# A change to a kernel

A Trainium2 kernel in raw Bass. Each change is traced through the code before it is run; then its result is given, and at the end why.

## The inputs

From the reference program:

~~~python
D_MODEL = 1024
BATCH = 1
SEQ = 512
DEPTH = 1
CHUNK = 64
EPS = 1e-6
RWKV_HEAD = 64
RWKV_HEADS = 8
RWKV_WIDTH = RWKV_HEADS * RWKV_HEAD
DECAY_LORA = 64
ICLR_LORA = 64
GATE_LORA = 128
GN_EPS = 64e-5
MLSTM_HEADS = 4
MLSTM_DK = 64
MLSTM_DV = 128
MLSTM_QK = MLSTM_HEADS * MLSTM_DK
MLSTM_WIDTH = MLSTM_HEADS * MLSTM_DV
CONV_WIDTH = 4
GATE_SOFTCAP = 15.0
MIX_WIDTH = RWKV_WIDTH + MLSTM_WIDTH
RWKV_COLS = 3 * RWKV_WIDTH + DECAY_LORA + ICLR_LORA + GATE_LORA
MLSTM_COLS = 2 * MLSTM_QK + 2 * MLSTM_WIDTH + 2 * MLSTM_HEADS
IN_COLS = RWKV_COLS + MLSTM_COLS
N_GROUPS = 4
EXPERTS_PER_GROUP = 8
N_EXPERTS = N_GROUPS * EXPERTS_PER_GROUP
TOP_K = 2
D_EXPERT = 256
D_CONV = D_MODEL
CONV_WIDTH_2 = 31
SSM_EXPAND = 2
D_INNER = SSM_EXPAND * D_MODEL
HEAD_DIM = 64
N_SSM_HEADS = D_INNER // HEAD_DIM
D_STATE = 128
SSM_CONV_WIDTH = 4
D_XBC = D_INNER + 2 * N_GROUPS * D_STATE
D_FF = ((8 * D_MODEL // 3 + 255) // 256) * 256
NORM_EPS = 1e-6
LN_EPS = 1e-5
def setup_inputs(seed=0):
    out = dict(first_inputs(seed))
    for name, value in second_inputs(seed + 1).items():
        if name != "x":
            out[name + "_2"] = value
    return out
def setup_inputs(seed=0):
    import zlib
    import numpy as np
    out = dict(_drawn_inputs(seed))
    spreads = {}
    factors = {'ada_b': 4.462,
     'mix_norm_w': 7.935,
     'rwkv_w_up': 22.04,
     'rwkv_k_k': 200.0,
     'rwkv_k_a': 4.494,
     'rwkv_gn_w': 64.0,
     'rwkv_gn_b': 200.0,
     'mlstm_conv_b': 200.0,
     'mlstm_i_b': 64.0,
     'mlstm_hn_w': 64.0,
     'ffn_norm_w': 31.816,
     'moe_b_group': 64.0,
     'moe_b_router': 64.0,
     'b_ada_mix_2': 5.571,
     'conv_dw_b_2': 8.0,
     'conv_ln_w_2': 3.976,
     'conv_ln_b_2': 35.732,
     'ssm_conv_b_2': 8.0,
     'd_skip_2': 8.0,
     'ssm_norm_w_2': 3.068,
     'b_ada_ffn_2': 4.781,
     'rwkv_w0': 8.0,
     'mlstm_conv_w': 8.0,
     'mlstm_f_b': 8.0}
    for name, (base, spread) in spreads.items():
        noise = np.random.default_rng([zlib.crc32(name.encode()), seed]).standard_normal(out[name].shape)
        drawn = base * np.exp(spread * noise) if base else spread * noise
        out[name] = __import__('jax').numpy.asarray(drawn.astype(out[name].dtype))
    for name, factor in factors.items():
        out[name] = (out[name] * factor).astype(out[name].dtype)
    return out
~~~

## The kernel

This version passes the check below. Parts that the changes do not touch are left out, as marked.

~~~python
from contextlib import ExitStack
import numpy as np
import concourse.bass as bass
from concourse import mybir
ALU = mybir.AluOpType
ACT = mybir.ActivationFunctionType
F32 = mybir.dt.float32
F32R = mybir.dt.float32r
AX = mybir.AxisListType
P = 128
T = 512
D = 1024
# ... lines 13 to 15 left out
RING = 6
MORE = 18
UNIT = 8 * P
# ... lines 19 to 30 left out
MOE_FIRST = 34
MOE_UNITS = PAIRS * PAIR_UNITS
CAP_E = 64
NG = 4
EG = 8
# ... lines 36 to 53 left out
CONSTS = [
    ("ident", 128), ("ones", 128), ("head_ones", 128), ("strict64", 64), ("causal64", 64), ("eye64", 64), ("spare", 64),
    ("causal", 128), ("levels", 6 * 128), ("reset64", T), ("reset128", T),
# ... lines 57 to 59 left out
CON, NCON = {}, 0
for _name, _n in CONSTS:
    CON[_name] = NCON
# ... lines 63 to 74 left out
FIRST = 6
SH_M, SC_M, G_M, SH_F, SC_F, G_F = (8 * i for i in range(6))
SH_2, SC_2, G_2, SH_3, SC_3, G_3 = (48 + 8 * i for i in range(6))
GOES_ON = {
# ... lines 79 to 118 left out
    "later": ("x_landed", 32),
# ... lines 120 to 220 left out
class Steps:
    def __init__(self, engine, semaphore):
        self.engine, self.semaphore, self.count = engine, semaphore, 0
    def mark(self, instruction):
        instruction.then_inc(self.semaphore, 1)
        self.count += 1
    def wait(self):
        self.engine.wait_ge(self.semaphore, self.count)
def two_block_program(nc, x_d, w_d, mod_w_d, c_d, col_d, con_d, sma_d, lora_d, combine_d, h_d, y_d, table_d, x_kept_d, out_d):
    with ExitStack() as ctx:
# ... lines 231 to 237 left out
        def at_count(name, n):
            semaphore = S(name)
            while name in GOES_ON:
                name, before = GOES_ON[name]
                n = n + before
            return semaphore, n
# ... lines 244 to 247 left out
        def halves(name, over, offset, *shape):
            return nc.alloc_sbuf_tensor_at(name, [P, *shape], F32R, offset=base[over] + 4 * offset)
        ring = sb("ring", [P, RING, UNIT])
# ... lines 251 to 253 left out
        con = sb("con", [P, NCON])
# ... lines 255 to 265 left out
        AW = 29920
        arena = sb("arena", [P, AW])
        bank = [ctx.enter_context(nc.psum_tensor(f"bank{b}", [P, T], F32)) for b in range(8)]
        def area(offset, *shape):
            n = int(np.prod(shape))
            assert offset + n <= AW, (offset, n)
            v = arena[:, offset:offset + n]
            if len(shape) == 2:
                v = v.rearrange("p (a b) -> p a b", a=shape[0])
            if len(shape) == 3:
                v = v.rearrange("p (a b c) -> p a b c", a=shape[0], b=shape[1])
            return v
        def column(name, i=0, rows=P):
            return col[0:rows, COL[name] + i:COL[name] + i + 1]
        def constant(name, i=0, n=P, rows=P):
            return con[0:rows, CON[name] + i * n:CON[name] + i * n + n]
        def row_to_all(row, rows, lo=0):
            i = CON["ident"] + row
            return con[lo:lo + rows, i:i + 1].broadcast_to([rows, P])
        def row_to_half(row, rows):
            i = CON["ident"] + row
            return con[0:rows, i:i + 1].broadcast_to([rows, 64])
        ident, ones, head_ones = constant("ident"), constant("ones"), constant("head_ones")
        gates_w = sma[:, SMA["gates"]:SMA["gates"] + 64].rearrange("p (k n) -> p k n", k=8)
        router_w = sma[:, SMA["router"]:SMA["router"] + 288].rearrange("p (k n) -> p k n", k=8)
        dt_w = sma[:, SMA["dt"]:SMA["dt"] + 256].rearrange("p (k n) -> p k n", k=8)
        silu_c = late[:, 0, :]
        LATE_SLOTS = [(0, late[:, 1, :], 128), (1, late[:, 2, :], 256), ("_a", arena[:, 0:D], 0), ("_b", arena[:, D:2 * D], 0)]
        OUT_SLOTS = [(0, late[:, 1, :], 224), (1, late[:, 2, :], 352), ("_out", arena[:, 8192:8192 + D], 0)]
        lora_up, g_up = late[:, 1, 0:512], late[:, 1, 512:D]
        router_b = sma[:, SMA["router_b"]:SMA["router_b"] + 36]
        hi_ring_1 = [halves("hi_ring_1a", "arena", 23656, UNIT), halves("hi_ring_1b", "arena", 27752, UNIT)]
        hi_ring_2 = halves("hi_ring_2", "arena", AW - 2 * UNIT, 2, UNIT)
        SPLIT_1 = M_TILES + R_TILES + KD
        IN_UNITS = 14 * NG
        MIX_UNITS = IN_UNITS + 2 * KD
        MIX_FIRST = MOE_FIRST + MOE_UNITS
        FFN_FIRST = MIX_FIRST + MIX_UNITS + 4 * KD
        hi_start_2 = halves("hi_start_2", "arena", 22616, 2, UNIT)
# ... lines 305 to 310 stand in the diff
                return hi_ring_1[u % 2][:, :]
            if u < SPLIT_1:
# ... lines 313 to 318 stand in the diff
        first_w = area(6192, FIRST, UNIT)
        first_lo_r = halves("first_lo", "arena", 6192, FIRST, UNIT)
        first_hi_r = halves("first_hi", "arena", 13416, FIRST, UNIT)
        early_ones = area(6192 + FIRST * UNIT, P)
        def mod_column(i):
            return i if i >= MOD_EARLY else (SC_M if i % 2 == 0 else SH_M) + i // 2
        in_h_hi_r = halves("in_h_hi", "xT", 0, KD, T)
        gates_lo_r = halves("gates_lo", "sma", SMA["gates"], 8, 8)
        gates_hi_r = ctx.enter_context(nc.sbuf_tensor("gates_hi", [P, 8, 8], F32R))
        ring_r = halves("lo_ring", "ring", 0, RING, UNIT)
        hT_r = halves("h_lo", "hT", 0, KD, T)
        mix_h_hi_r = halves("mix_h_hi", "xT", 0, KD, T)
        dt_lo_r = halves("dt_lo", "sma", SMA["dt"], 8, 32)
        dt_hi_r = ctx.enter_context(nc.sbuf_tensor("dt_hi", [P, 8, 32], F32R))
        m_proj = area(0, M_TILES, TP)
        r_proj = area(6192, R_TILES, TP)
        q_k = area(13416, 4, T)
        v_tok = area(15464, TT, MH * P)
        k_tok = area(17512, TT, 256)
        q_head = area(18536, MH, T)
        q_inter = area(20584, MH, T)
        probs = area(22632, 2, MH * P)
        m_square, m_gain = area(15464, MH, T), area(20584, MH, T)
        gate_row = [area(24680 + T * i, T) for i in range(6)]
        m_state = area(28776, 2, 256)
        m_cols = area(29288, 2 * TT * MH)
        m_carry = area(29320, MH * TT)
        m_small = area(29336, 64)
        mod_ring = area(19560, MOD_RING, D)
        y_mlstm = area(2064, 4, T)
        def x_in(t, lo=0, n=T):
            return r_proj[:, t, PAD + lo:PAD + lo + n]
        at = {}
        def column_half(i):
            return con[:, CON["half_col"] + i:CON["half_col"] + i + 1]
        y_hi_r = halves("y_hi", "arena", 15464, KD, T)
        y_mlstm_r = halves("y_mlstm_lo", "arena", 2064, 4, T)
        y_rwkv_r = halves("y_rwkv_lo", "arena", 6192 + 4 * TP, RW, TP)[:, :, PAD:TP]
        decay = area(0, TT, MH * P)
# ... lines 358 to 619 left out
        def chains(k):
            first = 4 * (k // 2) + k % 2
            return first, first + 2
# ... lines 623 to 628 left out
        def pe_rwkv(pe, mm, flip, take, out_half):
# ... lines 630 to 718 left out
            pe.wait_ge(*at_count("unit_done", M_TILES + R_TILES))
# ... lines 720 to 725 left out
            def beside(s):
# ... lines 727 to 730 left out
                elif s >= 8:
# ... lines 732 to 952 left out
        def dve_rwkv(dve, steps, modulate, mod_bias, half_add):
# ... lines 954 to 1003 left out
            dve.wait_ge(*at_count("unit_done", M_TILES + R_TILES))
            for q in range(2 * TT):
                masked("ab", q, [ab[:, q, :]], "strict64")
# ... lines 1007 to 1012 left out
            eye = constant("eye64", 0, 64).rearrange("p (a t) -> p a t", a=1).broadcast_to([P, 8, 64])
# ... lines 1014 to 1082 left out
        def pool_rwkv(pool, steps, lower_out):
            for l in range(6):
                for k in range(4):
                    for x, q in enumerate(chains(k)):
                        if l == 0:
                            pool.wait_ge(*at_count("pairs", q + 1))
                        elif l == 1:
# ... lines 1090 to 1092 left out
                        pool.tensor_tensor(four(level_t[:, q, :]), four(ab[:, q, 0:256]),
                                           constant("levels", l, 64).rearrange("p (a t) -> p a t", a=1).broadcast_to([P, 4, 64]), ALU.mult).then_inc(S("level"), 1)
# ... lines 1095 to 1122 left out
        first, second = area(7656, TT, EG), area(7696, TT, EG)
# ... lines 1124 to 1140 left out
        more_ring = area(AW - MORE * UNIT, MORE, UNIT)
# ... lines 1142 to 1183 left out
        def pe_dense(pe, mm, weights):
# ... lines 1185 to 1188 left out
            def pair(p, turn, odd, first=False):
                if first:
# ... lines 1191 to 1193 left out
                for j in range(4):
                    w = [weights(turn, odd, 2 * j + e) for e in range(2)]
                    for kk in range(2):
                        k = 2 * j + kk
                        for e in range(2):
                            for x in range(4):
                                last = mm(bank[4 * e + x][:, :], w[e][:, kk * 512 + x * P:kk * 512 + x * P + P], hT[:, k, :], k == 0, k == KD - 1)
                            if kk:
                                last.then_inc(S("unit_done"), 1)
                w = [weights(turn, odd, 8 + i) for i in range(4)]
                pe.wait_ge(*at_count("moe_act", p * 4 + 4))
                for n in range(KD):
                    for i in range(4):
                        f, e = divmod(i, 2)
                        last = mm(bank[n][:, :], w[i][:, n * P:n * P + P], expert_act[:, e, f, :], i == 0, i == 3)
                        if n == KD - 1:
                            last.then_inc(S("unit_done"), 1)
# ... lines 1211 to 1213 left out
            with pe.Fori(0, PAIRS // 2 - 1) as i:
# ... lines 1215 to 1237 left out
        def act_dense(act):
# ... lines 1239 to 1244 left out
            def silu(p):
                act.wait_ge(*at_count("unit_done", p * PAIR_UNITS + (at["moe_units"] + 8)))
# ... lines 1247 to 1250 left out
            with act.Fori(1, PAIRS) as p:
                silu(p)
        def dve_moe(dve, steps):
# ... lines 1254 to 1280 left out
            first_max(first[:, :, :], chosen[:, :, :], m1, constant("rank8", 0, 8), EG)
            step(dve.scalar_tensor_tensor(ranked[:, :, :], first[:, :, :], -3.0e38, chosen[:, :, :], ALU.mult, ALU.add))
# ... lines 1283 to 1285 left out
            for o, within in zip(pick, (first, second)):
# ... lines 1287 to 1329 left out
        def dve_dense(dve, pick, w1, w2):
# ... lines 1331 to 1336 left out
            def pair(p, first):
# ... lines 1338 to 1346 left out
                if not first:
                    dve.wait_ge(*at_count("moe_add", p * KD))
                for n in range(KD):
                    if n < KD - 1:
                        dve.wait_ge(*at_count("down_done", p * 7 + (n + 1)))
                    else:
                        dve.wait_ge(*at_count("unit_done", p * PAIR_UNITS + (at["moe_units"] + PAIR_UNITS)))
                    if first:
# ... lines 1355 to 1358 left out
            with dve.Fori(1, PAIRS) as p:
# ... lines 1360 to 1385 left out
        def pool_dense(pool):
# ... lines 1387 to 1389 left out
            with pool.Fori(1, PAIRS) as p:
# ... lines 1391 to 1393 left out
        def pe_sparse(pe, mm, flip, weights):
            def turn_rows(p, par, landed, first=False):
                pe.wait_ge(*at_count(f"gathered{par}", landed))
                if not first:
# ... lines 1398 to 1402 left out
            def gate_up(p, par, turn):
                pe.wait_ge(*at_count("expert_in", p * 2 + 2))
                for j in range(4):
                    w = [weights(turn, par, 2 * j + e) for e in range(2)]
                    for kk in range(2):
                        k = 2 * j + kk
                        for e in range(2):
# ... lines 1410 to 1412 left out
                            if kk:
                                last.then_inc(S("unit_done"), 1)
            def down(p, par, turn, first=False):
# ... lines 1416 to 1421 left out
                for half in range(2):
                    if not first:
                        pe.wait_ge(*at_count("sparse_y", p * 2 + (half - 1)))
                    for i in range(4):
# ... lines 1426 to 1428 left out
                        if half:
                            last.then_inc(S("unit_done"), 1)
# ... lines 1431 to 1436 left out
            with pe.Fori(0, PAIRS // 2 - 1) as i:
# ... lines 1438 to 1450 left out
        def act_sparse(act):
# ... lines 1452 to 1455 left out
            def silu(p):
                act.wait_ge(*at_count("unit_done", p * PAIR_UNITS + (at["moe_units"] + 8)))
# ... lines 1458 to 1470 left out
            with act.Fori(0, PAIRS // 2 - 1) as i:
# ... lines 1472 to 1480 left out
        def dve_sparse(dve):
# ... lines 1482 to 1484 left out
            def weigh(p, par, stored):
                weight = table_w[:, 2 * p + 1:2 * p + 2] if isinstance(p, int) else table_w[:, bass.ds(p * 2 + 1, 1)]
                for half in range(2):
# ... lines 1488 to 1491 left out
                    else:
                        dve.wait_ge(*at_count("unit_done", p * PAIR_UNITS + (at["moe_units"] + PAIR_UNITS)))
# ... lines 1494 to 1499 left out
            with dve.Fori(0, PAIRS // 2 - 1) as i:
# ... lines 1501 to 1516 left out
                if p >= 2:
                    pool.wait_ge(*at_count("rows_turned", 2 * (p - 1)))
                pool.indirect_dma_start(out=rows_in[:, p % 2, :], out_offset=None, in_=h_d,
                                        in_offset=bass.IndirectOffsetOnAxis(ap=slot_table[:, 2 * p:2 * p + 1], axis=0)).then_inc(S(f"gathered{p % 2}"), 16)
            pool.wait_ge(*at_count("y_stored0", 16 * PAIRS // 2))
            pool.wait_ge(*at_count("y_stored1", 16 * PAIRS // 2))
            for tt in range(TT):
                for j in range(2):
                    r = 2 * TT + j * TT + tt
                    pool.indirect_dma_start(out=y_pick[:, 2 * tt + j, :], out_offset=None, in_=y_d,
                                            in_offset=bass.IndirectOffsetOnAxis(ap=rows_u[:, r:r + 1], axis=0)).then_inc(S(f"picked{tt}"), 16)
        SH = 8
        y_ssm = area(0, 16, T)
        conv_sig = area(8192, 2, T)
        conv_y = area(9280, KD, T)
        xbc_raw = area(13376, 6, TP)
        xbc_of = [area(16472, 6, T), late[:, :, :].rearrange("p a (b t) -> p (a b) t", t=T)]
        x_dt = area(19544, TT, 512)
        x_w = area(21592, 2, 512)
        b_tok2 = area(22616, TT, P)
        states = area(23128, TT - 1, 512)
        cb = area(24664, TT, P)
        seg = [area(25176, T), area(25688, T), area(8192, T), area(8704, T)]
        exp_acs = [rstd[:, 0, :], rstd[:, 1, :]]
        row_tmp, row_dt = rstd[:, 0, :], rstd[:, 1, :]
        row_dtw, row_acs = area(26200, T), area(26712, T)
        group_gain = area(26200, T)
        ssm_cols = area(27224, 3 * TT * NE)
        last_exp = area(27608, NE * TT)
        a_pos = area(27736, 1)
        last_rows = area(27740, NE * TT)
        ln_square = area(13376, KD, T)
        ln_gain = sma[:, 0:T]
        conv_y_r, conv_hi_r = halves("conv_lo", "arena", 9280, KD, T), halves("conv_hi", "arena", 13376, KD, T)
        y_ssm_r, ssm_hi_r = halves("y_ssm_lo", "arena", 0, 16, T), halves("y_ssm_hi", "arena", 9280, 16, T)
        merged_hi_r = halves("merged_hi", "arena", 23640, KD, T)
        M_HOMES = [("arena", 18496), ("arena", 19008), ("arena", 17472), ("arena", 17984),
                   ("con", CON["levels"]), ("con", CON["reset64"]), ("arena", 21592), ("arena", 22104)]
        merged = [(arena if over == "arena" else con)[:, lo:lo + T] for over, lo in M_HOMES]
        merged_r = [halves(f"merged_lo{n}", over, lo, T) for n, (over, lo) in enumerate(M_HOMES)]
        sig = [area(22616, T), area(19544, T)]
        LATER = float(2.0 ** 60)
        later_r = halves("later", "con", CON["levels"] + T, P)
        ident_r = halves("ident_r", "con", CON["levels"] + T + P, P)
        G_UNITS = 14
        X_ORDER = (4, 5, 0, 1, 2, 3)
        DT, DTW, ACS = range(3)
        def ssm_col(which, tt, g):
            c = (which * TT + tt) * NE + SH * g
            return ssm_cols[:, c:c + SH]
        def channel(g, i):
            return 4 * g + i if i < 4 else (16 if i == 4 else 20) + g
        def n_ssm_conv(g, r, tap):
            return 24 * g + 8 * (r // 2) + 2 * tap + r % 2 + 1
        def pe_mix2(pe, mm, flip, take, project, project_both, norm_add, rotation):
            h_tiles = [(mix_h_hi_r[:, k, :], hT_r[:, k, :]) for k in range(KD)]
            def unit_in(g, u):
                if u < 4:
                    i = u // 2
                    if u % 2 == 0:
                        project(("conv_a", g, i), ("conv_y", 2 * (g * TAPS + TAPS - 1) + i + 1), h_tiles, None, None, 6 + i)
                    else:
                        project(("conv_b", g, i), ("conv_gate", 2 * g + i + 1), h_tiles, None, None)
                elif u < 8:
                    project(("z", g, u - 4), ("z", 4 * g + u - 3), h_tiles, None, None)
                else:
                    project(("xbc", g, X_ORDER[u - 8]), ("xbc_raw", 6 * g + u - 7), h_tiles, None, None)
            def group_sum(g):
                out = take(("group_sum", g), ("group_mean", g + 1))
                for j in range(4):
                    pe.wait_ge(*at_count("group_square", 4 * g + j + 1))
                    last = mm(out[:, :], ones, xbc_of[g % 2][:, j, :], j == 0, j == 3)
                last.then_inc(S("group_sum_done"), 1)
            def b_and_c(g):
                b, c = xbc_of[g % 2][:, 4, :], xbc_of[g % 2][:, 5, :]
                out = take(("b_tok", g), ("b_tok", g + 1))
                pe.wait_ge(*at_count("xbc", 6 * g + 1))
                for tt in range(TT):
                    last = flip(out[:, tt * P:tt * P + P], b[:, tt * P:tt * P + P])
                last.then_inc(S("b_turned"), 1)
                out = take(("cb", g), ("cb", g + 1))
                pe.wait_ge(*at_count("xbc", 6 * g + 2))
                for tt in range(TT):
                    last = mm(out[:, tt * P:tt * P + P], b[:, tt * P:tt * P + P], c[:, tt * P:tt * P + P])
                last.then_inc(S("cb_done"), 1)
            def turn_x(g, tt):
# ... lines 1603 to 1612 left out
            def all_acs(g, j):
                for o in range(2):
# ... lines 1615 to 1617 left out
                    mm(out[:, :].rearrange("p (c t) -> p c t", c=TT), ident_r[:, :],
                       later_r[:, :].rearrange("p (a t) -> p a t", a=1).broadcast_to([P, TT, P]), False, True).then_inc(S("acs_done"), 1)
# ... lines 1620 to 1663 left out
            for g in range(NG - 1):
# ... lines 1665 to 1674 left out
                if g == 0:
                    pe.wait_ge(*at_count("ssm_cols", 2))
                    pe.wait_ge(*at_count("later", 2))
# ... lines 1678 to 1710 left out
            new_state(g, 0)
            turn_x(g, 1)
            out = take(("ln_var",), ("ln_log", 1))
            for k in range(KD):
                pe.wait_ge(*at_count("ln_square", k + 1))
                last = mm(out[:, :], ones, ln_square[:, k, :], k == 0, k == KD - 1)
            last.then_inc(S("ln_var_done"), 1)
            gate_conv(5)
            new_state(g, 1)
            turn_x(g, 2)
            gate_conv(6)
            new_state(g, 2)
            turn_x(g, 3)
            all_acs(g, 0)
            gate_conv(7)
            off(g, 0)
            all_acs(g, 1)
            for j in range(4):
                conv_out(j)
                diag(g, j)
                if j < 3:
                    off(g, j + 1)
                if j < 2:
                    all_acs(g, j + 2)
            conv_out(4)
            group_sum(g)
            for n in range(5, KD):
                conv_out(n)
            ssm_tiles = [(ssm_hi_r[:, k, :], y_ssm_r[:, k, :]) for k in range(16)]
            for n in range(KD):
                project(("g_ssm", n), ("sig", KD + n + 1), h_tiles, None, None)
                project(("ssm_out", n), ("merge_ssm", n + 1), ssm_tiles, "ssm_lo", list(range(1, 17)) if n == 0 else None)
            merged_tiles = [(merged_hi_r[:, k, :], merged_r[k][:, :]) for k in range(KD)]
            for n in range(KD):
                project(("w_out2", n), ("x_mix2", n + 1), merged_tiles, "merged_lo", list(range(1, KD + 1)) if n == 0 else None)
                if n == 0:
                    out = take(("norm_ffn2", "sum"), ("norm_ffn2_std", 1))
                else:
                    norm_add("norm_ffn2", out, n - 1)
# ... lines 1750 to 1756 stand in the diff
                    ready[0] += 1
            def after(*key):
                upper_through(at[("unit",) + key] + 1)
                act.wait_ge(*at_count("unit_done", at[("unit",) + key]))
            def gate_b(g, i):
                after("conv_b", g, i)
                if g:
                    act.wait_ge(*at_count("conv_u", 2 * (g - 1) + i + 1))
                if g >= 2:
                    act.wait_ge(*at_count("y_diag_done", SH * (g - 1)))
                act.activation(conv_sig[:, i, :], bank[at[("conv_b", g, i)]][:, :], ACT.Sigmoid).then_inc(S("conv_gate"), 1)
            def z_out(g, i):
                after("z", g, i)
                act.activation(y_ssm[:, 4 * g + i, :], bank[at[("z", g, i)]][:, :], ACT.Silu).then_inc(S("z"), 1)
            def raw_out(g, r):
                i = X_ORDER[r]
                after("xbc", g, i)
                if g:
                    act.wait_ge(*at_count("xbc_conv", n_ssm_conv(g - 1, r, 3)))
                elif r == 0:
                    act.wait_ge(*at_count("pads2", 1))
                act.activation(xbc_raw[:, i, PAD:TP], bank[at[("xbc", g, i)]][:, :], ACT.Copy).then_inc(S("xbc_raw"), 1)
            def xbc_silu(g, *turns):
                for r in turns:
                    i = X_ORDER[r]
                    x = xbc_of[g % 2][:, i, :]
                    act.wait_ge(*at_count("xbc_conv", n_ssm_conv(g, r, 3)))
                    act.activation(x, x, ACT.Silu, bias=column("ssm_conv_b_2", channel(g, i))).then_inc(S("xbc"), 1)
            def squares(g):
                for j in range(4):
                    act.wait_ge(*at_count("y_gated", 4 * g + j + 1))
                    act.activation(xbc_of[g % 2][:, j, :], y_ssm[:, 4 * g + j, :], ACT.Square).then_inc(S("group_square"), 1)
            def mean_out(g):
                act.wait_ge(*at_count("group_sum_done", g + 1))
                if g:
                    act.wait_ge(*at_count("y_ssm", 4 * g))
                act.activation(group_gain, bank[at[("group_sum", g)]][:, :], ACT.Identity, bias=column("eps_norm"), scale=1 / 512).then_inc(S("group_mean"), 1)
            def gain_out(g):
                act.wait_ge(*at_count("group_mean", g + 1))
# ... lines 1796 to 1820 left out
            upper_through(first + 1)
# ... lines 1822 to 1920 left out
            act.wait_ge(*at_count("unit_done", at[("unit", "conv_out", KD - 1)]))
# ... lines 1922 to 1929 left out
            for n in range(KD):
                act.wait_ge(*at_count("unit_done", at[("unit", "g_ssm", n)]))
# ... lines 1932 to 1940 left out
        def dve_mix2(dve, steps, modulate, mod_bias):
# ... lines 1942 to 1945 left out
            def gate_u(g):
                for i in range(2):
                    u = bank[at[("conv_a", g, i)]]
                    dve.wait_ge(*at_count("conv_gate", 2 * g + i + 1))
                    dve.wait_ge(*at_count("unit_done", at[("unit", "conv_a", g, i)]))
# ... lines 1951 to 1982 left out
            def x_out(g, tt):
# ... lines 1984 to 1992 left out
                elif g:
# ... lines 1994 to 2034 left out
            def merge_conv(n):
                dve.wait_ge(*at_count("sig", n + 1))
                dve.wait_ge(*at_count("unit_done", at[("unit", "conv_out", n)]))
                dve.tensor_tensor(merged[n], merged[n], bank[at[("conv_out", n)]][:, :], ALU.mult).then_inc(S("merge_conv"), 1)
            dve.memset(xbc_raw[:, :, 0:PAD], 0.0).then_inc(S("pads2"), 1)
            dve.tensor_scalar(later_r[:, :], constant("causal"), -LATER, LATER, ALU.mult, ALU.add).then_inc(S("later"), 1)
            dve.tensor_copy(ident_r[:, :], ident).then_inc(S("later"), 1)
# ... lines 2042 to 2137 left out
            for n in range(KD):
                dve.wait_ge(*at_count("sig", KD + n + 1))
                dve.wait_ge(*at_count("unit_done", at[("unit", "ssm_out", n)]))
# ... lines 2141 to 2154 left out
            for n in range(KD):
                dve.wait_ge(*at_count("unit_done", at[("unit", "w_out2", n)]))
# ... lines 2157 to 2160 left out
        ffn_act_r = halves("ffn_act_lo", "arena", 0, F_TILES, T)
        ffn_hi_r = halves("ffn_act_hi", "arena", 12288, F_TILES, T)
        ffn_h_hi_r = halves("ffn_h_hi", "arena", 23552, KD, T)
# ... lines 2164 to 2177 left out
        def act_ffn2(act, steps):
# ... lines 2179 to 2181 left out
            for n in range(F_TILES):
                act.wait_ge(*at_count("unit_done", at[("unit", "ffn_gate", n)]))
# ... lines 2184 to 2190 left out
        def dve_ffn2(dve, steps):
# ... lines 2192 to 2194 left out
            for n in range(F_TILES):
                dve.wait_ge(*at_count("ffn_silu", n + 1))
                dve.wait_ge(*at_count("unit_done", at[("unit", "ffn_up", n)]))
# ... lines 2198 to 2201 left out
            for n in range(KD):
                dve.wait_ge(*at_count("unit_done", at[("unit", "ffn_down", n)]))
# ... lines 2204 to 2207 left out
        def act_std(act, steps, name, eps="eps_norm", into=1):
            act.wait_ge(*at_count(name + "_sum", 1))
            steps.mark(act.activation(rstd[:, into, :], bank[at[(name, "sum")]][:, :], ACT.Ln, bias=column(eps), scale=1 / D))
            steps.wait()
            act.activation(rstd[:, into, :], rstd[:, into, :], ACT.Exp, scale=-0.5).then_inc(S(name + "_std"), 1)
        def act_shift(act, name, shift):
            for k in range(KD):
                act.wait_ge(*at_count(name + "_scaled", k + 1))
                act.activation(hT[:, k, :], hT[:, k, :], ACT.Identity, bias=mod[:, shift + k:shift + k + 1]).then_inc(S(name + "_h"), 1)
        def dve_norm(dve, steps, name, weight, scale, weight_2=None, between=None):
            if scale is not None:
                steps.mark(dve.scalar_tensor_tensor(gain[:, :], mod[:, scale:scale + KD], 1.0,
                                                    col[:, COL[weight]:COL[weight] + KD], ALU.add, ALU.mult))
                steps.wait()
            if weight_2 is not None:
                steps.mark(dve.tensor_tensor(gain[:, :], gain[:, :], col[:, COL[weight_2]:COL[weight_2] + KD], ALU.mult))
                steps.wait()
            dve.wait_ge(*at_count(name + "_std", 1))
            for k in range(KD):
                g = gain[:, k:k + 1] if scale is not None else column(weight, k)
                dve.scalar_tensor_tensor(hT[:, k, :], xT[:, k, :], g, rstd[:, 1, :], ALU.mult, ALU.mult).then_inc(
                    S(name + ("_scaled" if scale is not None else "_h")), 1)
                if between is not None and k:
                    between(k - 1)
            if between is not None:
                between(KD - 1)
        def act_shift_split(act, name, shift, upper_r):
            for k in range(KD):
                act.wait_ge(*at_count(name + "_scaled", k + 1))
                act.activation(upper_r[:, k, :], hT[:, k, :], ACT.Identity, bias=mod[:, shift + k:shift + k + 1]).then_inc(S(name + "_hi"), 1)
        def dve_lower(dve, name, shift, upper_r, k):
            dve.wait_ge(*at_count(name + "_hi", k + 1))
            dve.scalar_tensor_tensor(hT_r[:, k, :], hT[:, k, :], mod[:, shift + k:shift + k + 1], upper_r[:, k, :].bitcast(F32),
                                     ALU.add, ALU.subtract).then_inc(S(name + "_h"), 1)
        def n_landed(u):
            return 16 * ((u if u < MOE_FIRST else u - MOE_UNITS) // RING + 1)
        def act_upper(act, u):
            if u < FIRST:
                act.wait_ge(*at_count(f"landed{u}", 16))
# ... lines 2247 to 2253 stand in the diff
            def lower(u, done):
                pool.wait_ge(*at_count("split_hi", done))
                pool.tensor_tensor(ring_r[:, u % RING, :], ring[:, u % RING, :], hi_unit(u).bitcast(F32), ALU.subtract).then_inc(S("split"), 1)
            start = 0
            if first == FIRST:
                for j in range(RING):
                    lower(first + j, before + j + 1)
                    if j == 2:
                        pool.wait_ge(*at_count("unit_done", FIRST))
                        pool.memset(r_proj[:, :, 0:PAD], 0.0).then_inc(S("pads"), 1)
                split_gates(pool)
                start = 1
            if first == MIX_FIRST:
# ... lines 2267 to 2276 stand in the diff
                pool.wait_ge(*at_count(f"landed{u % RING}", landed))
                pool.wait_ge(*at_count("unit_done", used))
                hi, w = hi_unit(u), ring[:, u % RING, :]
                pool.tensor_tensor(hi, w, column("zero").broadcast_to([P, UNIT]), ALU.add).then_inc(S("split_hi"), 1)
                pool.wait_ge(*at_count("split_hi", done))
                pool.tensor_tensor(ring_r[:, u % RING, :], w, hi.bitcast(F32), ALU.subtract).then_inc(S("split"), 1)
            with pool.Fori(0, count // RING) as i:
                for j in range(RING):
                    u = first + j
                    split(u, i * 16 + n_landed(u), i * RING + (u + 1 - homes), i * RING + (before + j + 1))
            for j in range(count // RING * RING, count):
                u = first + j
                split(u, n_landed(u), u + 1 - homes, before + j + 1)
        def split_gates(pool):
            pool.wait_ge(*at_count("smalls_landed", 32))
            pool.tensor_tensor(gates_hi_r[:, :, :], gates_w, column("zero").rearrange("p (a b) -> p a b", a=1).broadcast_to([P, KD, 8]), ALU.add).then_inc(S("gates_hi"), 1)
            pool.wait_ge(*at_count("gates_hi", 1))
            pool.tensor_tensor(gates_lo_r[:, :, :], gates_w, gates_hi_r[:, :, :].bitcast(F32), ALU.subtract).then_inc(S("gates_lo"), 1)
        block = ctx.enter_context(nc.Block())
        @block.tensor
        def _(pe):
            unsplit = [FIRST]
            unit = [0]
            turn = [0]
            freed = [None] * 8
            def mm(out, lhsT, rhs, start=True, stop=True):
                return pe.matmul(out, lhsT, rhs, start=start, stop=stop, skip_group_check=True)
            def flip(out, x):
                return pe.matmul(out, x, ident, start=True, stop=True, is_transpose=True, skip_group_check=True)
            rotation = [8]
            def take(key, freed_by, b=None):
                if b is None:
                    b = turn[0] % rotation[0]
                    turn[0] = (b + 1) % rotation[0]
                if freed[b] is not None:
                    pe.wait_ge(*at_count(*freed[b]))
                freed[b] = freed_by
                at[key] = b
                return bank[b]
            def project_split(key, freed_by, rhs, ready, counts, b=None):
                out = None
                n = len(rhs)
                for u in range(-(-n // 8)):
# ... lines 2320 to 2325 left out
                    for k in range(min(8, n - 8 * u)):
                        i = 8 * u + k
                        if counts:
                            pe.wait_ge(*(at_count(ready, counts[i]) if isinstance(counts[i], int) else at_count(*counts[i])))
# ... lines 2330 to 2333 left out
                    last.then_inc(S("unit_done"), 1)
                at[("unit",) + key] = unit[0]
            def project_both(keys, rhs, ready, beside=None):
# ... lines 2337 to 2344 left out
                for k in range(KD):
                    pe.wait_ge(*at_count(ready, k + 1))
# ... lines 2347 to 2349 left out
                    for out, (w_hi, w_lo) in zip(outs, pairs):
# ... lines 2351 to 2353 left out
                        if k == KD - 1:
                            last.then_inc(S("unit_done"), 1)
# ... lines 2356 to 2364 left out
            def first_units():
                outs = [take(("m", u), ("m_proj", u + 1)) for u in range(FIRST)]
                for k in range(KD):
# ... lines 2368 to 2370 left out
                    for u in range(FIRST):
# ... lines 2372 to 2376 left out
                    for u in range(FIRST):
                        last = mm(outs[u][:, :], first_hi_r[:, u, w], lo, False, k == KD - 1)
                        if k == KD - 1:
                            last.then_inc(S("unit_done"), 1)
                for u in range(FIRST):
# ... lines 2382 to 2387 left out
            for t in range(FIRST, M_TILES):
# ... lines 2389 to 2419 left out
            def out_half(part, n):
# ... lines 2421 to 2426 left out
                for k in range(4):
                    if n == 0:
                        for count in ([(("y_lo", k + 1),)], [(("y_lo", 7), ("y_last", 2))])[part][0]:
                            pe.wait_ge(*at_count(*count))
# ... lines 2431 to 2434 left out
                if odd:
                    last.then_inc(S("unit_done"), 1)
# ... lines 2437 to 2460 left out
            unsplit[0] = unit[0] - (SPLIT_1 - FIRST)
# ... lines 2462 to 2466 left out
        def _(sp):
            def load_mod(i):
# ... lines 2469 to 2472 left out
                elif i < MOD_LATE:
                    slot, into = 1, late[:, 2, :]
                    sp.wait_ge(*at_count("mod_used", i))
                elif i < MOD_OUT:
# ... lines 2477 to 2483 left out
            def load_unit(u):
                if u >= 2 * RING:
                    sp.wait_ge(*at_count("unit_done", u - RING + 1))
                into = first_w[:, u, :] if u < FIRST else ring[:, u % RING, :]
# ... lines 2488 to 2493 left out
            for u in range(FIRST):
# ... lines 2495 to 2499 left out
            for u in range(FIRST, 2 * RING):
                load_unit(u)
            sp.dma_start(con[:, :], con_d).then_inc(S("consts_landed"), 16)
# ... lines 2503 to 2530 left out
            for y in range(RING):
                sp.wait_ge(*at_count("unit_done", MOE_FIRST + y - RING + 1))
                sp.dma_start(moe_slot(y), w_d[MOE_FIRST + y]).then_inc(S(f"moe_w{y // 2}"), 16)
            for y in range(RING, 2 * PAIR_UNITS):
                if y == RING:
                    sp.wait_ge(*at_count("unit_done", MOE_FIRST))
                sp.dma_start(moe_slot(y), w_d[MOE_FIRST + y]).then_inc(S(f"moe_w{y // 2}"), 16)
            with sp.Fori(1, PAIRS // 2) as i:
                for y in range(2 * PAIR_UNITS):
                    if y % 2 == 0:
                        sp.wait_ge(*at_count("unit_done", i * (2 * PAIR_UNITS) + (MOE_FIRST - 2 * PAIR_UNITS + y + 2)))
                    sp.dma_start(moe_slot(y), w_d[i * (2 * PAIR_UNITS) + (MOE_FIRST + y)]).then_inc(S(f"moe_w{y // 2}"), 16)
            def load_late(u):
                sp.wait_ge(*at_count("unit_done", u - RING + 1))
# ... lines 2545 to 2548 left out
            out_units = start + IN_UNITS
            assert start == MOE_FIRST + MOE_UNITS and out_units % RING == 0
            for u in range(start, start + RING):
                sp.wait_ge(*at_count("unit_done", u - 2 * PAIR_UNITS + 1))
# ... lines 2553 to 2556 left out
            with sp.Fori(0, (IN_UNITS - RING) // RING) as i:
                for j in range(RING):
                    u = start + RING + j
                    sp.wait_ge(*at_count("unit_done", i * RING + (u - RING + 1)))
                    sp.dma_start(ring[:, u % RING, :], w_d[i * RING + u]).then_inc(S(f"landed{u % RING}"), 16)
            for u in range(start + IN_UNITS // RING * RING, out_units):
# ... lines 2563 to 2576 left out
            with sp.Fori(out_units // RING + 9, rounds) as i:
                for u in range(RING):
                    sp.wait_ge(*at_count("unit_done", (i - 1) * RING + u + 1))
                    sp.dma_start(ring[:, u, :], w_d[i * RING + u]).then_inc(S(f"landed{u}"), 16)
            for u in range(total % RING):
                sp.wait_ge(*at_count("unit_done", (rounds - 1) * RING + u + 1))
# ... lines 2583 to 2588 left out
        def _(act):
# ... lines 2590 to 2600 left out
            for u in range(4, FIRST):
# ... lines 2602 to 2604 left out
            for u in range(FIRST, FIRST + 2):
                act_upper(act, u)
            act.wait_ge(*at_count("pads", 1))
            for t in range(M_TILES):
                if t >= FIRST:
                    act_upper(act, t + 2)
                act.wait_ge(*at_count("unit_done", at[("unit", "m", t)]))
                act.activation(m_proj[:, t, PAD:TP], bank[at[("m", t)]][:, :], ACT.Sigmoid if t >= 8 else ACT.Copy).then_inc(S("m_proj"), 1)
            act_mlstm_gates(act, steps)
            act.wait_ge(*at_count("pads", 2))
            def r_tile(t):
                if M_TILES + t + 2 < in_units:
                    act_upper(act, M_TILES + t + 2)
                act.wait_ge(*at_count("unit_done", at[("unit", "r", t)]))
                act.activation(x_in(t), bank[at[("r", t)]][:, :], ACT.Copy).then_inc(S("r_proj"), 1)
            r_tile(0)
            act_v_tok(act)
            r_tile(1)
            act_q_k(act)
            r_tile(2)
            act_gate_weights(act)
            r_tile(3)
            act_decay(act)
            r_tile(4)
            for tt in range(TT):
                r_tile(5 + tt)
                act_den_abs(act, tt)
            r_tile(9)
            act_head_squares(act)
            r_tile(10)
            act_head_gains(act, steps)
            for t in range(11, R_TILES):
                r_tile(t)
            def upper_out(j):
                if j == 0:
                    act.wait_ge(*at_count("mod_used", MOD_OUT))
                act_upper(act, OUT_FIRST + j)
            act_rwkv(act, steps, upper_out)
            for k in range(KD):
                if k in (2, 4):
                    upper_out(5 + k // 2)
                act.wait_ge(*at_count("x_mix", k + 1))
                act_square(act, "norm_ffn", k)
            act_std(act, steps, "norm_ffn")
            act_shift(act, "norm_ffn", SH_F)
# ... lines 2650 to 2656 stand in the diff
                act.activation(x_square[:, k, :], xT[:, k, :], ACT.Square).then_inc(S("norm_out_square"), 1)
            act_std(act, steps, "norm_mix2", "eps_square")
            act.wait_ge(*at_count("x_kept", 16 * KD))
            act_shift_split(act, "norm_mix2", SH_2, mix_h_hi_r)
            act_std(act, steps, "norm_out", into=0)
            act.wait_ge(*at_count("norm_out_std", 1))
            act.dma_start(x_kept_d[:, KD * T:], rstd[:, 0, :]).then_inc(S("kept_stored"), 16)
            act_mix2(act, steps)
            for k in range(KD):
                act.wait_ge(*at_count("x_mix2", k + 1))
                act_square(act, "norm_ffn2", k)
            act_std(act, steps, "norm_ffn2")
            act_shift_split(act, "norm_ffn2", SH_3, ffn_h_hi_r)
            act_ffn2(act, steps)
            for k in range(KD):
                act.wait_ge(*at_count("x_ffn2", k + 1))
                act_square(act, "norm_out2", k)
            act_std(act, steps, "norm_out2")
        @block.vector
        def _(dve):
            steps = Steps(dve, S("vector_step"))
            def modulate(lo, hi):
                for i in range(lo, hi):
                    if i < MOD_ARENA:
                        slot, landed, w = i % MOD_RING, 16 * (i // MOD_RING + 1), mod_ring[:, i % MOD_RING, :]
                    elif i < MOD_LATE:
                        slot, landed, w = 1, 16 * (MOD_ARENA // MOD_RING + i - MOD_ARENA + 1), late[:, 2, :]
                    elif i < MOD_OUT:
                        slot, w, before = LATE_SLOTS[(i - MOD_LATE) % 4]
                        landed = before + 16 * ((i - MOD_LATE) // 4 + 1)
                    else:
                        slot, w, before = OUT_SLOTS[(i - MOD_OUT) % 3]
                        landed = before + 16 * ((i - MOD_OUT) // 3 + 1)
                    dve.wait_ge(*at_count(f"mod_landed{slot}", landed))
                    if i in (0, 48, MOD_OUT):
                        dve.wait_ge(*at_count("silu_c", 1 + (0, 48, MOD_OUT).index(i)))
                    dve.scalar_tensor_tensor(w, w, 1.0, silu_c2 if 48 <= i < MOD_OUT else silu_c, ALU.mult, ALU.mult, accum_out=mod[:, mod_column(i):mod_column(i) + 1]).then_inc(S("mod_used"), 1)
            def mod_bias(lo, hi):
                dve.wait_ge(*at_count("mod_used", hi))
# ... lines 2696 to 2703 left out
            for u in range(FIRST):
# ... lines 2705 to 2752 left out
            def half_add(part, n):
# ... lines 2754 to 2758 left out
                else:
                    dve.wait_ge(*at_count("unit_done", at[("unit", "w_out", part, n)]))
# ... lines 2761 to 2781 left out
        def _(pool):
            pool.memset(m_proj[:, :, 0:PAD], 0.0).then_inc(S("pads"), 1)
            pool.memset(early_ones, 1.0).then_inc(S("ones"), 1)
            pool_lower(pool, FIRST, M_TILES + R_TILES - FIRST, FIRST)
# ... lines 2786 to 2788 left out
                pool.tensor_tensor(ring_r[:, u % RING, :], ring[:, u % RING, :], hi_unit(u).bitcast(F32), ALU.subtract).then_inc(S("split"), 1)
# ... lines 2790 to 2799 left out
            pool_split(pool, MIX_FIRST + MIX_UNITS, 4 * KD, SPLIT_1 + MIX_UNITS)
            pool.wait_ge(*at_count("mod_used", MODS))
            pool_split(pool, FFN_FIRST, at["splits"] - (FFN_FIRST - MIX_FIRST), SPLIT_1 + FFN_FIRST - MIX_FIRST, 3)
def _units(w, columns=None):
# ... lines 2804 to 2810 left out
    return t.reshape(n // P, P, units, UNIT).transpose(0, 2, 1, 3).reshape(-1, P, UNIT)
def weight_stream(a):
# ... lines 2813 to 2815 left out
    halves = _units(np.concatenate([w_out[512:], w_out[:512]])).reshape(4, 2, P, 2, 512)
    parts += [halves.transpose(3, 0, 2, 1, 4).reshape(KD, P, UNIT)]
    down = a["moe_w_down"][0].reshape(NE, 2, P, D)
    for p in range(PAIRS):
        gate_up = [np.concatenate([a["moe_w_gate"][0, e], a["moe_w_up"][0, e]], axis=1).reshape(4, 2, P, 512).transpose(0, 2, 1, 3).reshape(4, P, UNIT)
                   for e in (2 * p, 2 * p + 1)]
        parts += [np.stack(gate_up, axis=1).reshape(8, P, UNIT)]
# ... lines 2823 to 2846 left out
def column_array(a):
# ... lines 2848 to 2851 left out
    for name, _ in COLUMNS:
        if name == "d_skip_2":
            put(name, np.repeat(a[name][0], 64))
        elif name in ("mlstm_i_b", "mlstm_f_b"):
            out[:4, COL[name]] = a[name][0]
        elif name in ("dt_bias_2", "a_log_2"):
            out[:32, COL[name]] = a[name][0]
        elif name.startswith("eps") or name in ("one", "zero", "kk_floor", "kk_floor_off"):
# ... lines 2860 to 2864 left out
def const_array():
# ... lines 2866 to 2868 left out
    def put(name, v):
        out[:v.shape[0], CON[name]:CON[name] + v.shape[1]] = v
# ... lines 2871 to 2875 left out
    put("strict64", within < t64)
    put("causal64", within <= t64)
    put("eye64", within == t64)
    put("causal", s <= t)
    put("levels", np.concatenate([(within // (2 << l) == t64 // (2 << l)) & ((within >> l) % 2 == 0) & ((t64 >> l) % 2 == 1)
# ... lines 2881 to 2931 left out
~~~

## The check

Each version is built for the chip and then run in the instruction-level simulator with its race detector on. The run must end, and the outputs must be finite and agree with the reference within bounds. A version can fail by a data race, a semaphore race, a deadlock, NaN or inf, wrong values, a read of memory that it has not written, or a refusal by the build. The simulator fills memory that was never written with NaN and refuses most reads of bytes that still belong to an earlier tile.

## Change 1, to the kernel above

~~~diff
--- before.py
+++ after.py
@@ -305,6 +305,7 @@
         hi_late = halves("hi_late", "late", D, UNIT)
         hi_out = [hi_late, halves("hi_late_2", "late", 2 * D, UNIT)]
         OUT_FIRST = M_TILES + R_TILES
+        hi_in_2 = [hi_ring_2[:, 0, :], hi_ring_2[:, 1, :], halves("hi_con", "con", CON["levels"], UNIT)[:, :]]
         hi_ffn = [hi_late[:, :], hi_ring_2[:, FFN_FIRST % 2, :], hi_ring_2[:, 1 - FFN_FIRST % 2, :]]
         def hi_unit(u):
             if u < OUT_FIRST:
@@ -313,6 +314,8 @@
                 return hi_out[u % 2][:, :]
             if u < MIX_FIRST + 2:
                 return hi_start_2[:, u - MIX_FIRST, :]
+            if u < MIX_FIRST + IN_UNITS:
+                return hi_in_2[(u - MIX_FIRST) % 3]
             if u < FFN_FIRST:
                 return hi_ring_2[:, u % 2, :]
             return hi_ffn[(u - FFN_FIRST) % 3]
@@ -1750,7 +1753,7 @@
             norm_add("norm_ffn2", out, KD - 1)
         def act_mix2(act, steps):
             first = at["first_split"]
-            ready = [first + 4]
+            ready = [first + 5]
             def upper_through(u):
                 while ready[0] <= min(u, first + MIX_UNITS - 1):
                     act_upper(act, ready[0])
@@ -2247,7 +2250,9 @@
                 act.activation(first_hi_r[:, u, :], first_w[:, u, :], ACT.Copy).then_inc(S("split_hi"), 1)
                 return
             act.wait_ge(*at_count(f"landed{u % RING}", n_landed(u)))
-            if u >= MIX_FIRST + 4 or FIRST + 2 <= u < MIX_FIRST:
+            if MIX_FIRST + 5 <= u < MIX_FIRST + IN_UNITS:
+                act.wait_ge(*at_count("unit_done", u - 2))
+            elif u >= MIX_FIRST + IN_UNITS or FIRST + 2 <= u < MIX_FIRST:
                 act.wait_ge(*at_count("unit_done", u - 1))
             act.activation(hi_unit(u), ring[:, u % RING, :], ACT.Copy).then_inc(S("split_hi"), 1)
         def pool_lower(pool, first, count, before):
@@ -2267,10 +2272,11 @@
                 for j in range(RING):
                     lower(first + j, before + j + 1)
                 start = 1
-            with pool.Fori(start, count // RING) as i:
+            stop = (IN_UNITS if first == MIX_FIRST else count) // RING
+            with pool.Fori(start, stop) as i:
                 for j in range(RING):
                     lower(first + start * RING + j, i * RING + (before + j + 1))
-            for j in range(count // RING * RING, count):
+            for j in range(stop * RING, count):
                 lower(first + j, before + j + 1)
         def pool_split(pool, first, count, before, homes=2):
             def split(u, landed, used, done):
@@ -2650,7 +2656,7 @@
             act_moe(act, steps)
             act.preload_act_table_set(LN_EXP)
             act.wait_ge(*at_count("unit_done", MIX_FIRST))
-            for u in range(MIX_FIRST, MIX_FIRST + 4):
+            for u in range(MIX_FIRST, MIX_FIRST + 5):
                 act_upper(act, u)
             for k in range(KD):
                 act.wait_ge(*at_count("x_moe", k + 1))
~~~

### Trace

1. The diff, hunk by hunk.
 - H1 adds `hi_in_2`: the two halves of `hi_ring_2` (arena) and a new F32R view `hi_con` over `con`, starting at `CON["levels"]`, UNIT = 1024 words per partition.
 - H2 makes `hi_unit(u)` use `hi_in_2[(u - MIX_FIRST) % 3]` for MIX_FIRST+2 up to MIX_FIRST+IN_UNITS-1.
 - H3 moves `ready` in `act_mix2` from first+4 to first+5.
 - H4 changes the ScalarE wait on `unit_done` to u-2 for MIX_FIRST+5 up to MIX_FIRST+IN_UNITS-1. From MIX_FIRST+IN_UNITS on it stays u-1.
 - H5 stops the Pool `Fori` at IN_UNITS // RING when first is MIX_FIRST and unrolls the rest.
 - H6 has ScalarE split five units, not four, before the norm work.

2. Homes by number. IN_UNITS = 14*4 = 56. Write u as MIX_FIRST+d. d = 0, 1 use `hi_start_2`. d = 2 gives 2 % 3 = 2, so `hi_con`. d = 3 gives `hi_ring_2` 0, d = 4 gives `hi_ring_2` 1, d = 5 gives `hi_con`. A middle trip: d = 29 gives `hi_con`. Near the end: 53 gives `hi_con`, 54 gives half 0, 55 gives half 1.

3. Does reuse inside the three homes hold? ScalarE at d = 5 waits `unit_done` >= MIX_FIRST+3, which says units through d = 2 are finished. The previous tenant of `hi_con` is d = 2, so PE has finished with it. d = 6 waits MIX_FIRST+4, which covers d = 3. d = 29 waits MIX_FIRST+27, which covers d = 26. Pool's lower of each unit precedes PE's use of the lower half. The rotation is sound against its own tenants.

4. Does the seam to the two-home scheme hold? 34 is even, and the homes from d = 56 up to `FFN_FIRST` depend on u % 2. MOE_UNITS is PAIRS*PAIR_UNITS. With N_EXPERTS = 32, PAIRS = 16, so the total is even. d = 56 takes half 0, last used by d = 54, and waits `unit_done` >= MIX_FIRST+55, covering d = 54. d = 57 takes half 1 and waits MIX_FIRST+56, covering d = 55. This closes.

5. Does the Pool loop name the same addresses? The body is traced for u = first + start*RING + j, with start = 1, and repeats every 6 units. 6 % 3 = 0, so each trip has the same home. stop = 56 // 6 = 9, so trips 1..8 cover d = 6..53. The unrolled tail starts at j = 54 with its own `before + j + 1`. No unit is skipped or doubled. The call with first == FIRST keeps count // RING.

6. Can the deeper prefetch deadlock? `after(key)` asks for splits through unit index+2, since `at[("unit",)+key]` is index+1. For index n that is d = n+2, waiting `unit_done` >= MIX_FIRST+n, which is met before the unit itself finishes. That is no harder than the following wait for n+1. At the seam the wait is n+1, the same count. H6's unit d = 4 needs only `landed`, and the ring has six slots. `sp` loads `start .. start+RING` after old MoE counts. No cycle appears.

7. What else lives in `con` at those words? `CONSTS` gives "levels" 6*128 = 768 columns, then "reset64" 512. `hi_con` is levels+0 .. levels+1023: all of levels and the first 256 columns of reset64. The printed reader of "levels" as a mask is `pool_rwkv`, long before. But the second block has tenants of its own:
 - `later_r = halves("later", "con", CON["levels"] + T, P)`: levels+512..639.
 - `ident_r = halves("ident_r", "con", CON["levels"] + T + P, P)`: levels+640..767.
 - `M_HOMES` 4 and 5: levels+0..511 and reset64, which is levels+768..1279.
 All of these overlap `hi_con`.

8. When are `later_r` and `ident_r` live? VectorE writes them in `dve_mix2`, after `dve.memset(xbc_raw...)`: `dve.tensor_scalar(later_r...)` and `dve.tensor_copy(ident_r...)`, with no printed wait before them. PE reads them in every `all_acs`: `mm(out..., ident_r[:, :], later_r[:, :]...)`, after `pe.wait_ge(*at_count("later", 2))` in group 0 only. They are reused through the last group's `all_acs(g, j + 2)`, so they must keep their value across the whole mix.

9. Is the d = 2 tenant ordered with that VectorE write? ScalarE writes `hi_con` for d = 2 in the H6 loop, before `act_std(... "norm_mix2" ...)`. A VectorE norm waiting on that std would be after it, though the exact call order of VectorE is left out. PE then reads `hi_con` as a weight for unit d = 2, in the `conv_b` project of group 0, i = 0. PE starts once the `norm_mix2_h` counts are there, and VectorE goes on to the `later` writes with no wait on `unit_done`. Nothing printed makes VectorE wait for PE's unit 2. Engines have separate streams and are ordered only by semaphores, per the Trainium skill's big-picture page. PE's read of levels+512..767 and VectorE's write there are therefore unordered.

10. And the d = 5 tenant? ScalarE writes `hi_con` after `unit_done` >= MIX_FIRST+3. That wait comes from PE; no wait on "later" appears in `act_upper`. VectorE's writes of `later_r` and ScalarE's write for d = 5 touch the same bytes, with at most incidental ordering. Then d = 8, 11, ... 53 each rewrite the region. Besides `landed`, `act_upper` waits only for a PE unit three back, and no `acs_done` wait is printed in it. PE's `all_acs` for groups 0..2 lies among these units, reading what ScalarE may be overwriting.

11. Would the values survive if timing were kind? They would not: once d = 5 is split, `ident_r` holds 128 columns of a projection weight, and nothing rewrites it before `all_acs`. The decay mask would be a product of weights. That fault comes after the race of steps 9 and 10, which the detector meets at group 0.

12. `merged` homes 4 and 5 look later: gate_conv(5) stands in the last group, near or after the final in-unit. The exact lines are left out, so nothing is added from them.

13. Legality: `halves` already makes F32R views over "con", the ScalarE output is SBUF, and the 1024 words fit inside levels, reset64 and reset128. The build has no printed reason to refuse.

14. Weighing: the rotation, counts, seam and loop bounds hold. The new home does not, because it covers `later_r` and `ident_r`, live from the start of `dve_mix2` through the final `all_acs`. On every schedule there are accesses by ScalarE, VectorE and PE to the same bytes with no semaphore between them. The corrupted values (F, or even E) are a consequence met later. The forecast is that the race detector stops the run early in the second mix.

Verdict before the run: it fails with a data race (chance of passing: 3 in 100).

### Result

The version failed with a data race.

~~~text
RaceCondition: Single-core race (core 0)
WRITE(later_80) without proper synchronization with prior op READ(hi_con_55) which is Pool instruction #145, but this WRITE is only synchronized with Pool instructions through #104.
Prior Instruction I-15571 :  PL TensorTensor wait:S[split_hi]>=37 out=[dt.float32r@lo_ring_60_set:[[6144, 128], [1, 1024]]] in=[dt.float32@ring_set:[[6144, 128], [1, 1024]], dt.float32@hi_con_55_set:[[1024, 128], [1, 1024]]] op=AluOpType.subtract  update:S[split]++1
Current Instruction I-13665 : DVE TensorScalarPtr out=[dt.float32r@later_80_set:[[128, 128], [1, 128]]] in=[dt.float32@con_set+640:[[2642, 128], [1, 128]], -1152921504606847000, 1152921504606847000] op0=AluOpType.mult reverse0=False op1=AluOpType.add reverse1=False apply_transpose=False is_tensor_scalar_addr=False is_scalar_tensor_tensor=False is_tensor_tensor_scan=False negate_second_output=False  update:S[x_landed]++1
~~~

## Trying a fix

Steps 7 to 9 found this overlap. The message shows its Pool side: 34 + 2 + 1 = 37 makes `split_hi` >= 37 the lowering of unit d = 2, whose read of `hi_con` is unordered with VectorE's `later` write. The lasting constants need words outside `hi_con`, and `merged` home 5 can yield them.

~~~diff
--- before.py
+++ after.py
@@ -1555,11 +1555,11 @@
         merged_hi_r = halves("merged_hi", "arena", 23640, KD, T)
         M_HOMES = [("arena", 18496), ("arena", 19008), ("arena", 17472), ("arena", 17984),
-                   ("con", CON["levels"]), ("con", CON["reset64"]), ("arena", 21592), ("arena", 22104)]
+                   ("con", CON["levels"]), ("con", CON["levels"] + T), ("arena", 21592), ("arena", 22104)]
         merged = [(arena if over == "arena" else con)[:, lo:lo + T] for over, lo in M_HOMES]
         merged_r = [halves(f"merged_lo{n}", over, lo, T) for n, (over, lo) in enumerate(M_HOMES)]
         sig = [area(22616, T), area(19544, T)]
         LATER = float(2.0 ** 60)
-        later_r = halves("later", "con", CON["levels"] + T, P)
-        ident_r = halves("ident_r", "con", CON["levels"] + T + P, P)
+        later_r = halves("later", "con", CON["levels"] + UNIT, P)
+        ident_r = halves("ident_r", "con", CON["levels"] + UNIT + P, P)
         G_UNITS = 14
         X_ORDER = (4, 5, 0, 1, 2, 3)
~~~

The 1280 words of levels and reset64 now hold `hi_con` at 0..1023, `later_r` and `ident_r` at 1024..1279, so reset128 stays whole. The two `merged` homes lie inside `hi_con`, and the gate units that fill them likely follow unit d = 53, its last tenant. The new risk is a left-out reader of reset64 or levels late in the program. No count changes, so a pass is likely. Chance of passing: 86 in 100.

The patched version passed the check.

The run confirms that the separated columns pass; the patched version was not run on a chip. The patch cures the fault and keeps all of the change: third home, deeper lookahead and loop bounds. No wait is added. It leans on gate units following unit d = 53, since both `merged` homes now lie inside `hi_con`; the try guessed that order from left-out lines, and no run tested the changed `M_HOMES` line alone.

## Why change 1 failed

The rule comes from the code: a constant that must stay intact through the mix may share no bytes with a home that weight halves rotate through, and any other write to such a home's bytes must be ordered after the reads of the half that it replaces. Before change 1 no weight half lived in those columns during the second block, so VectorE's unguarded writes of `later_r` and `ident_r` were safe.

A chip would be harmed too. Engines are ordered only by semaphores (the Trainium skill's big-picture page), and units from `MIX_FIRST + 5` on rewrite both constants while `all_acs` still needs them (not run).

The trace in hindsight. Step 7 decided it by laying `hi_con` over `later_r` and `ident_r`; step 9 found the unordered VectorE write. Step 9 names PE's weight read as the other side, while the message names Pool's read in `lower`: same bytes, same missing order. Step 9 also misnames unit d = 2: by the printed `unit_in`, unit 2 of a group is `conv_a` with i = 1, not `conv_b` with i = 0, which changes nothing in the argument. Step 11 is false in "nothing rewrites it before `all_acs`". Units 8, 11 and on rewrite it, as step 10 says; what is missing is a restoring write. The result settles the doubt whether left-out VectorE lines order the `later` write: they do not cover Pool #145. The second fault, corrupted `ident_r` and `later_r`, was never reached by the failing run, and the patched version removes its ground by moving both constants. Placing `all_acs` of groups 0 to 2 among the units rested partly on left-out lines, as did the timing of the `merged` homes in step 12.

To carry over. When a change places a new rotating buffer over a constant area thought dead, list every view at those columns, including ones defined far below, and check that none is live while the buffer rotates and that each write through such a view is ordered against the buffer's reads and writes. Count every engine that reads the new buffer, the lower-half subtract on Pool included.
